# A change to a kernel

A Trainium2 kernel in raw Bass. Each change is traced through the code before it is run; then its result is given, and at the end why.

## The inputs

From the reference program:

~~~python
D_MODEL = 1024
BATCH = 1
SEQ = 256
DEPTH = 2
CTX_LEN = 256
GRID_W = 64
HEAD_DIM = 64
AXIS_DIM = HEAD_DIM // 2
ATTN_WIDTH = D_MODEL // 2
N_Q_HEADS = ATTN_WIDTH // HEAD_DIM
N_KV_HEADS = N_Q_HEADS // 4
KV_WIDTH = N_KV_HEADS * HEAD_DIM
FOURIER_WIDTH = D_MODEL // 4
FOURIER_GROUP = 64
N_FOURIER_GROUPS = FOURIER_WIDTH // FOURIER_GROUP
GMLP_WIDTH = D_MODEL // 4
GMLP_HEAD = 64
N_GMLP_HEADS = GMLP_WIDTH // GMLP_HEAD
CHUNK = 128
Q_BLOCK = 128
MIX_WIDTH = ATTN_WIDTH + FOURIER_WIDTH + GMLP_WIDTH
IN_WIDTH = ATTN_WIDTH + 2 * KV_WIDTH + FOURIER_WIDTH + 2 * GMLP_WIDTH
SPLITS = [ATTN_WIDTH, ATTN_WIDTH + KV_WIDTH, ATTN_WIDTH + 2 * KV_WIDTH,
          ATTN_WIDTH + 2 * KV_WIDTH + FOURIER_WIDTH,
          ATTN_WIDTH + 2 * KV_WIDTH + FOURIER_WIDTH + GMLP_WIDTH]
D_FF = 4 * D_MODEL
ROPE_THETA = 10000.0
EPS = 1e-6
MOBA_HEADS = 4
DIFF_HEADS = 4
DSA_HEADS = 4
DIFF_V_DIM = 2 * HEAD_DIM
IDX_HEADS = 8
IDX_DIM = 64
MOBA_BLOCK = 256
MOBA_TOPK = 3
def setup_inputs(seed=0):
    out = dict(first_inputs(seed))
    for name, value in second_inputs(seed + 1).items():
        if name != "x":
            out[name + "_2"] = value
    return out
def setup_inputs(seed=0):
    import zlib
    import numpy as np
    out = dict(_drawn_inputs(seed))
    spreads = {}
    factors = {'norm1_g': 5.821,
     'norm2_g': 3.144,
     'q_norm_g': 8.0,
     'k_norm_g': 8.0,
     'gmlp_v_g': 8.0,
     'b_spatial': 8.0,
     'q_norm_g_2': 11.096,
     'k_norm_g_2': 10.555,
     'diff_lambda_2': 3.998,
     'diff_subln_g_2': 8.0,
     'ffn_norm_g_2': 7.93}
    for name, (base, spread) in spreads.items():
        noise = np.random.default_rng([zlib.crc32(name.encode()), seed]).standard_normal(out[name].shape)
        drawn = base * np.exp(spread * noise) if base else spread * noise
        out[name] = __import__('jax').numpy.asarray(drawn.astype(out[name].dtype))
    for name, factor in factors.items():
        out[name] = (out[name] * factor).astype(out[name].dtype)
    return out
~~~

## The kernel

This version passes the check below. Parts that the changes do not touch are left out, as marked.

~~~python
from contextlib import ExitStack
import numpy as np
import concourse.bass as bass
from concourse import mybir
F32 = mybir.dt.float32
F32R = mybir.dt.float32r
BF16 = mybir.dt.bfloat16
ALU = mybir.AluOpType
ACT = mybir.ActivationFunctionType
AX = mybir.AxisListType
P = 128
D = 1024
KT = D // P
NT = 256
TT = NT // P
DH = 64
EPS = 1e-6
DEPTH = 2
# ... lines 19 to 22 left out
WIDE = KT // 2
# ... lines 24 to 34 left out
def constant_table():
# ... lines 36 to 43 left out
    norm = 1.0 / np.sqrt(NT * DH)
# ... lines 45 to 60 left out
        self.n, self.it, self.step, self.last = {}, None, {}, {}
# ... lines 62 to 67 left out
    def add(self, name, k=1):
        self.n[name] = self.n.get(name, 0) + k
    def begin(self, it, step):
        self.it, self.step, self.last = it, step, dict(self.n)
# ... lines 72 to 76 left out
        self.it, self.step = None, {}
def run_chunks(eng, n, count, per_chunk, body, tail=0, least=1):
# ... lines 79 to 96 left out
def build(nc, A, consts, out, debug=None):
    top = ExitStack()
    with top:
        def sb(name, shape, dt=F32, stack=top):
            return stack.enter_context(nc.sbuf_tensor(name, shape, dt))
        def sem(name):
            return top.enter_context(nc.semaphore(name))
        residual = sb("residual", [P, KT, 2 * NT])
        act_hi = sb("act_hi", [P, KT, NT], F32R)
        act_lo = sb("act_lo", [P, KT, NT], F32R)
# ... lines 107 to 111 left out
        for name, w in CONSTS.items():
            cols[name] = const[:, at:at + w]
            at += w
        ident, sel, mask = cols["ident"], cols["sel"], cols["mask"]
# ... lines 116 to 122 stand in the diff
        mod = sb("mod", [P, 48, 2])
        mscale = sb("mscale", [P, 2, KT, 2])
        norm_g = sb("norm_g", [P, 2, KT])
# ... lines 126 to 143 stand in the diff
            cond_raw = sb("cond_raw", [P, 4, KT, 2], stack=s)
            mod_rows = sb("mod_rows", [4, 4, CW], stack=s)
            bias_rows = sb("bias_rows", [6 * KT, P], stack=s)
        with ExitStack() as s:
# ... lines 148 to 161 left out
        with ExitStack() as s:
# ... lines 163 to 170 left out
            cos_g2 = sb("cos_g2", [P, 6, TT, DH], stack=s)
            sin_g2 = sb("sin_g2", [P, 6, TT, DH], stack=s)
# ... lines 173 to 176 left out
            with ExitStack() as s2:
                probs2 = sb("probs2", [P, 6, NT], stack=s2)
# ... lines 179 to 196 left out
        hidden = sem("hidden")
        residual_new = sem("residual_new")
# ... lines 199 to 212 left out
        params2_in = sem("params2_in")
# ... lines 214 to 226 left out
        rows_ready = sem("rows_ready")
# ... lines 228 to 247 left out
        lam_exp = sem("lam_exp")
        lam_sums = sem("lam_sums")
# ... lines 250 to 255 left out
        A_ = A
        TOTAL = [0]
        def program(ph):
            ph.load()
            ph.params(0)
            for l in range(DEPTH):
                ph.ada(l)
# ... lines 263 to 269 stand in the diff
                    ph.attend1(s)
                    ph.fourier()
# ... lines 272 to 290 stand in the diff
            ph.finish()
        PER_CHUNK = {}
        def tiles(ap, k):
            return ap.rearrange("p (k n) -> p k n", k=k)
        class Phases:
            def __init__(self, eng):
                self.e, self.n = eng, Tally()
                self.behind = ()
# ... lines 299 to 302 left out
            params2 = params
            def ada(self, l): self.chunks("ada", 24)
            def up(self, kind, count, w): self.chunks(kind, count)
            def down(self, kind, count, w, s, gate, norm_next):
                self.chunks("down", count)
                self.n.add("residual", KT)
            def chunks(self, kind, count):
                self.n.add("chunks", count)
                if kind in ("rows1", "rows2", "ada"):
                    self.n.add("drained_act", count)
                if kind == "relu2":
                    self.n.add("drained_act", count)
                    self.n.add("hidden", count)
                if kind == "silu":
# ... lines 317 to 323 stand in the diff
                self.n.add("chunks", len(plan))
                self.n.add("drained_act", len(plan))
            def attend1(self, s):
# ... lines 327 to 401 left out
        def items2():
            out = []
            for h in range(4):
                for qt in range(TT):
                    n = (qt + 1) * P
                    half = DH * (h % 2)
                    o = bank[6][half:half + DH, h // 2 * NT + qt * P:h // 2 * NT + (qt + 1) * P]
                    out.append(dict(scores=[(pair("mq", h, qt * P, n), pair("mk", h, 0, n), mask_b[:])], keys=qt + 1,
                                    v=[proj2[:, i, MV + h * DH:MV + (h + 1) * DH] for i in range(qt + 1)], o=o,
                                    done=(6, 0) if h == 3 and qt == TT - 1 else None))
            dsa = []
            for h in range(4):
                for qt in range(TT):
                    n = (qt + 1) * P
                    half = DH * (h % 2)
                    o = bank[7][half:half + DH, h // 2 * NT + qt * P:h // 2 * NT + (qt + 1) * P]
                    dsa.append(dict(scores=[(pair("sq", h, qt * P, n), pair("sk", h, 0, n), seen[:, qt, 0:n])],
                                    keys=qt + 1, o=o, done=(7, 6) if h == 3 and qt == TT - 1 else None,
                                    v=[proj2[:, i, SV + h * DH:SV + (h + 1) * DH] for i in range(qt + 1)]))
            for qt in range(TT):
                for h in range(4):
                    n = (qt + 1) * P
                    o = bank[7 - qt][:, h * P:(h + 1) * P]
                    out.append(dict(scores=[(pair("dq", 2 * h + i, qt * P, n), pair("dk", 2 * h + i, 0, n), mask_b[:])
                                            for i in range(2)],
                                    keys=qt + 1, o=o, diff=True, done=(7 - qt, ("rows", qt)) if h == 3 else None,
                                    v=[proj2[:, i, DV + h * P:DV + (h + 1) * P] for i in range(qt + 1)]))
            return out + dsa
        class Sync(Phases):
            def load(self):
                super().load()
                self.e.dma_start(rows_in[:, 0:TT, :], A_["x"][0].rearrange("(t p) n -> p t n", p=P)).then_inc(inputs_in, 16)
                self.e.dma_start(rows_in[:, TT:, :], A_["ctx"][0].rearrange("(t p) n -> p t n", p=P)).then_inc(inputs_in, 16)
# ... lines 435 to 457 left out
            def up(self, kind, count, w):
# ... lines 459 to 461 left out
                gate, up_ = (w[k][w["l"]].rearrange("(k p) n -> p k n", p=P) for k in ("w", "w2"))
# ... lines 463 to 495 left out
        class Pool(Phases):
            def load(self):
                super().load()
                nc.gpsimd.memset(ones[:], 1.0).then_inc(preset, 1)
                nc.gpsimd.memset(neg_half[:], -0.5).then_inc(preset, 1)
                for i, name in enumerate(("c", "c_ctx")):
                    src = A_["c"][0] if name == "c" else A_["c_ctx"]
                    self.e.dma_start(cond_raw[:, 0, :, i], src.rearrange("(k p) -> p k", p=P), allow_slow_non_contiguous=True).then_inc(cond_in, 16)
                self.e.wait_ge(preset, 2)
            def ada(self, l):
                if l == 0:
                    self.e.wait_ge(turned_out, 8)
                else:
                    self.e.wait_ge(residual_new, self.n("residual"))
                self.e.dma_start(bias_rows[:], A_["b_ada"][l].rearrange("(j p) -> j p", p=P)).then_inc(params_in, 16)
                super().ada(l)
            def params(self, l):
                e = self.e
                if l:
                    e.wait_ge(residual_new, self.n("residual"))
                for i, k in enumerate(("norm1_g", "norm2_g")):
                    e.dma_start(norm_g[:, i, :], A_[k][l].rearrange("(k p) -> p k", p=P), allow_slow_non_contiguous=True).then_inc(params_in, 16)
                at = 0
                for k, w in (("q_norm_g", DH), ("k_norm_g", DH), ("gmlp_v_g", 256)):
                    e.dma_start(gains1[:, at:at + w], A_[k][l:l + 1, :].broadcast_to([P, w])).then_inc(params_in, 16)
                    at += w
                e.dma_start(w_sp[:], A_["w_spatial"][l].rearrange("h p q -> p h q")).then_inc(params_in, 16)
                e.dma_start(b_sp[:], A_["b_spatial"][l].rearrange("h p -> p h"), allow_slow_non_contiguous=True).then_inc(params_in, 16)
# ... lines 524 to 543 stand in the diff
                    if step:
                        e.wait_ge(folded, 3 * n("norm") + step)
                    nc.gpsimd.tensor_tensor(o, a, b, ALU.add).then_inc(folded, 1)
                fold(0, 2, wide[:, 0:2, :], wide[:, 0:2, :], wide[:, 2:4, :])
                fold(1, 3, wide[:, 0:2, :], wide[:, 0:2, :], wide[:, 4:6, :])
                fold(2, 3, wide[:, 0:1, :], wide[:, 0:1, :], wide[:, 1:2, :])
                self.power(0, TT)
                n.add("norm", 1)
            def rows(self, plan, w, l):
                n, e = self.n, self.e
                n.add("tables", 1)
                e.wait_ge(tables_ready, n("tables"))
                r = m = 0
                for j, c in enumerate(plan):
                    n.add("drained_act", 1)
                    h = c.get("heads")
                    if h:
                        e.wait_ge(drained_act, n("drained_act"))
                        if r >= 2:
                            e.wait_ge(rows_ready, n("rows", r - 1))
                        x = h["x"]
                        nc.gpsimd.tensor_tensor(heads_of(tiles(h["a"][:, r % 2, 0:TT * h["n"] * DH], TT)), x,
                                                h["cos"].unsqueeze(2).broadcast_to([P, TT, h["n"], DH]), ALU.mult).then_inc(rope_cos, 1)
# ... lines 567 to 586 left out
        class Scalar(Phases):
# ... lines 588 to 590 left out
            def order(self, ins):
                ins.then_inc(act_order, 1)
                self.n.add("act_order", 1)
                self.e.wait_ge(act_order, self.n("act_order"))
            def split(self, k, halves=(0, 1)):
                n, e = self.n, self.e
                c = n.static("chunks") + k
                e.wait_ge(raw_loaded[c % RAW], self.loaded(c, k))
                for h in halves:
                    if 2 * c + h >= SPLIT:
                        e.wait_ge(multiplied, n("halves", 2 * k + h + 1 - SPLIT))
                    nc.scalar.copy(w_hi[:, (2 * c + h) % SPLIT, :], raw[:, c % RAW, h * 1024:(h + 1) * 1024]).then_inc(hi_ready, 1)
# ... lines 603 to 606 left out
            def stream(self, count, kind, drain, extra=None, tail=0, finish=None, early=False):
# ... lines 608 to 624 left out
            def catch_up(self):
                if self.behind:
                    self.split(1, self.behind)
                    self.behind = ()
            def load(self):
# ... lines 630 to 632 left out
                nc.scalar.activation(cond_raw[:, 1, :, :], cond_raw[:, 0, :, :], ACT.Exp, scale=-1.0).then_inc(cond_exp, 1)
# ... lines 634 to 642 left out
            def up(self, kind, count, w):
                n, e = self.n, self.e
                if kind == "relu2":
                    def drain(j, at):
                        if j >= 2:
                            e.wait_ge(hidden, n("hidden", -1))
# ... lines 649 to 655 left out
                    self.stream(count, kind, drain, dict(drained_act=1, hidden=1))
                else:
                    def drain(j, at):
                        if j >= 2:
                            e.wait_ge(hidden, n("hidden", -1))
                        ex = fa[:, j % 2, 0:NT]
                        self.order(nc.scalar.activation(ex, bank[j % 4][:, 0:NT], ACT.Exp, scale=-1.0))
                        nc.scalar.add(ex, ex, 1.0).then_inc(gate_exp, 1)
                    def finish(j, at):
                        n.add("hidden", 1)
# ... lines 666 to 668 left out
                        nc.scalar.copy(hid_hi[:, bass.ds(at, 1), :], tiles(fb[:, j % 2, 0:NT], 1)).then_inc(gate_hi, 1)
                    self.stream(count, kind, drain, dict(hidden=1, gated=1, act_order=1), finish=finish)
            def down(self, kind, count, w, s, gate, norm_next):
                n, e = self.n, self.e
                def finish(j, at):
                    if norm_next and j >= count - WIDE:
                        self.square(s, j - (count - WIDE), True)
                self.stream(count, kind, None, tail=WIDE, finish=finish, early=True)
                n.add("residual", KT)
            def square(self, s, c, updated):
                for k, w in ((2 * c, 2),) if c < WIDE - 1 else ((2 * c, 1), (2 * c + 1, 1)):
                    if updated:
# ... lines 681 to 687 stand in the diff
                        e.wait_ge(residual_new, n("residual"))
                    for c in range(WIDE):
                        self.square(s, c, False)
                self.catch_up()
                self.var0 += 1
                for k in range(KT):
                    e.wait_ge(modulated, KT * n("norm") + k + 1)
                    o, x = act_hi[:, k, :], wide[:, k, :]
                    if b == 1:
                        ins = nc.scalar.activation(o, x, ACT.Identity, bias=mod[:, 24 * which + k, s:s + 1])
                    else:
                        ins = nc.scalar.copy(o, x)
                    ins.then_inc(norm_hi, 1)
                n.add("norm", 1)
                n.add("pow", 1)
            def turn_out(self, dst, src, scale=None):
                n, e = self.n, self.e
                e.wait_ge(turned, n("turned", 1))
                if scale is None:
                    nc.scalar.copy(dst, src).then_inc(turned_out, 1)
                else:
                    nc.scalar.mul(dst, src, scale).then_inc(turned_out, 1)
                n.add("turned", 1)
            def mix_out(self, b, k):
                nc.scalar.copy(act_hi[:, k:k + 2, :], tiles(b, 2)).then_inc(mix_hi, 1)
            def rows(self, plan, w, l):
# ... lines 714 to 733 left out
                def finish(j, at):
                    if j < len(plan) and "gelu" in plan[j]:
                        e.wait_ge(gelu_in, n("gelus", 1))
                        g = gtmp[:, :, 256 * plan[j]["gelu"]:256 * (plan[j]["gelu"] + 1)]
                        nc.scalar.activation(g, g, ACT.Tanh, scale=float(np.sqrt(2 / np.pi))).then_inc(gelu_tanh, 1)
# ... lines 739 to 755 left out
            def attention(self, items, probs, probs_t):
                n, e = self.n, self.e
                s0, i0 = n.static("scores"), n.static("items")
                first = [0]
                for it in items:
                    first.append(first[-1] + len(it["scores"]))
                slots = probs.shape[1]
                def exps(j):
                    if j >= len(items):
                        return
                    for s in range(first[j], first[j + 1]):
                        width = items[j]["keys"] * P
                        e.wait_ge(max_ready, s0 + s + 1)
                        if s >= slots:
                            prev = next(x for x in range(len(items)) if first[x] <= s - slots < first[x + 1])
                            e.wait_ge(prob_turned, i0 + prev + 1)
                        nc.scalar.activation(probs[:, s % slots, 0:width], bank[s % 4][:, 0:width], ACT.Exp,
                                             bias=neg_max[:, s:s + 1], accum_out=total[:, s:s + 1]).then_inc(exped, 1)
                def out_(j):
                    done = items[j]["done"] if j >= 0 else None
                    if done and not isinstance(done[1], tuple):
                        e.wait_ge(mixed, i0 + j + 1)
                        self.mix_out(bank[done[0]][:], done[1])
                exps(0)
                exps(1)
                for j, it in enumerate(items):
                    exps(j + 2)
                    e.wait_ge(prob_turned, i0 + j + 1)
                    if j >= 3:
                        e.wait_ge(mixed, i0 + j - 2)
                    w = it["keys"]
                    nc.scalar.copy(probs_t[:, j % 3, 0:w, :], tiles(bank[4 + j % 2][:, 0:w * P], w)).then_inc(prob_t, 1)
                    out_(j - 2)
                out_(len(items) - 2)
                out_(len(items) - 1)
                n.add("scores", first[-1])
                n.add("items", len(items))
# ... lines 793 to 804 left out
            def spatial_gate(self):
                n, e = self.n, self.e
                self.turn_out(w_sp_t[:], tiles(bank[3][:], 4))
# ... lines 808 to 811 left out
            def attend2(self, l):
                n, e = self.n, self.e
                self.attention(items2(), probs2, probs_t2)
                for t in range(TT):
                    e.wait_ge(mix_full, 2 * n("gmlp") + 2 * l + t + 1)
                    self.mix_out(bank[4 + t][:], 2 + 2 * t)
                self.var0 += TT
                n.add("mix", 4)
# ... lines 820 to 826 stand in the diff
                    for t in range(TT):
                        e.wait_ge(turned, n("turned", 1))
                        for q in range(2):
# ... lines 830 to 832 left out
        class Vector(Phases):
            def order(self, ins):
                ins.then_inc(dve_order, 1)
                self.n.add("dve_order", 1)
                self.e.wait_ge(dve_order, self.n("dve_order"))
            def split(self, k, halves=(0, 1)):
                n, e = self.n, self.e
                c = n.static("chunks") + k
                for h in halves:
                    e.wait_ge(hi_ready, n("halves", 2 * k + h + 1))
                    slot = (2 * c + h) % SPLIT
                    nc.vector.tensor_tensor(w_lo[:, slot, :], raw[:, c % RAW, h * 1024:(h + 1) * 1024],
                                            w_hi[:, slot, :].bitcast(F32), ALU.subtract).then_inc(lo_ready, 1)
            def stream(self, count, drain, extra=None, tail=0, finish=None, early=False):
                n = self.n
                self.catch_up()
# ... lines 849 to 862 left out
            def catch_up(self):
                if self.behind:
                    self.split(1, self.behind)
                    self.behind = ()
            def load(self):
                n, e = self.n, self.e
                for k in range(KT):
                    e.wait_ge(turned, k + 1)
                    nc.vector.tensor_copy(residual[:, k, :], bank[k][:]).then_inc(turned_out, 1)
# ... lines 872 to 881 left out
                nc.vector.tensor_tensor(cond[:, :, 2:4], cond_raw[:, 2], cond[:, :, 0:2].bitcast(F32),
                                        ALU.subtract).then_inc(cond_ready, 1)
# ... lines 884 to 911 left out
            def up(self, kind, count, w):
                n, e = self.n, self.e
                if kind == "relu2":
# ... lines 915 to 917 left out
                    def finish(j, at):
# ... lines 919 to 922 left out
                        nc.vector.tensor_tensor(hid_lo[:, bass.ds(at * 2, 2), :], tiles(fb[:, j % 2, :], 2),
                                                hid_hi[:, bass.ds(at * 2, 2), :].bitcast(F32), ALU.subtract).then_inc(hidden, 1)
                    self.stream(count, drain, dict(drained_act=1, hidden=1, squared=1, dve_order=1), finish=finish)
                else:
                    def drain(j, at):
# ... lines 928 to 930 left out
                        self.order(nc.vector.tensor_tensor(ex, b[:, 0:NT], ex, ALU.mult))
                        nc.vector.tensor_tensor(f, b[:, NT:2 * NT], ex, ALU.mult).then_inc(gated, 1)
                    def finish(j, at):
                        f = fb[:, j % 2, 0:NT]
                        n.add("silus", 1)
                        n.add("hidden", 1)
                        n.add("gated", 1)
                        e.wait_ge(gate_hi, n("silus"))
                        nc.vector.tensor_tensor(hid_lo[:, bass.ds(at, 1), :], tiles(f, 1),
                                                hid_hi[:, bass.ds(at, 1), :].bitcast(F32), ALU.subtract).then_inc(hidden, 1)
                    self.stream(count, drain, dict(silus=1, hidden=1, gated=1, dve_order=2), finish=finish)
            def down(self, kind, count, w, s, gate, norm_next):
                n, e = self.n, self.e
                def finish(j, at):
                    c = j - (count - WIDE)
# ... lines 946 to 948 left out
                    for d in (2 * c, 2 * c + 1):
                        x = residual[:, d, s * NT:(s + 1) * NT]
                        src = tiles(bank[4 + c][:], 2)[:, d % 2, :]
                        if gate is None:
                            nc.vector.tensor_tensor(x, src, x, ALU.add).then_inc(residual_new, 1)
                        else:
# ... lines 955 to 963 stand in the diff
                e.wait_ge(rstd_ready, n("pow"))
# ... lines 965 to 970 stand in the diff
                    o, x, hi = act_lo[:, k, :], wide[:, k, :], act_hi[:, k, :].bitcast(F32)
                    if b == 1:
                        ins = nc.vector.scalar_tensor_tensor(o, x, mod[:, 24 * which + k, s:s + 1], hi, ALU.add, ALU.subtract)
                    else:
# ... lines 975 to 981 stand in the diff
                        low(k - 1)
                low(KT - 1)
                n.add("norm", 1)
            def mix_out(self, b, k):
# ... lines 986 to 988 left out
                nc.vector.tensor_tensor(act_lo[:, k:k + 2, :], tiles(b, 2), act_hi[:, k:k + 2, :].bitcast(F32),
                                        ALU.subtract).then_inc(mix_lo, 1)
# ... lines 991 to 993 left out
            def tables(self, b, cos_g, sin_g, gain):
                kinds = gain.shape[1]
                cos, sin = rope[b]
                nc.vector.tensor_tensor(cos_g[:], cos.unsqueeze(1).broadcast_to([P, kinds, TT, DH]),
                                        gain.unsqueeze(2).broadcast_to([P, kinds, TT, DH]), ALU.mult)
                axes = 2 if b == 1 else 1
                w = DH // axes // 2
                for a in range(axes):
                    for half in range(2):
                        lo, other = (2 * a + half) * w, (2 * a + 1 - half) * w
                        ins = nc.vector.tensor_tensor(
                            sin_g[:, :, :, lo:lo + w], sin[:, :, lo:lo + w].unsqueeze(1).broadcast_to([P, kinds, TT, w]),
                            gain[:, :, other:other + w].unsqueeze(2).broadcast_to([P, kinds, TT, w]), ALU.mult)
                ins.then_inc(tables_ready, 1)
            def rows(self, plan, w, l):
                n, e = self.n, self.e
                roped = [c["heads"] for c in plan if "heads" in c]
                block2 = roped[0]["block"] == 2
# ... lines 1012 to 1018 stand in the diff
                e.wait_ge(tables_ready, n("tables"))
                sines = {}
                norms = []
                def scratch_of(h, name, r):
                    return heads_of(tiles(h[name][:, r % 2, 0:TT * h["n"] * DH], TT))
                def first_half(j):
                    h, m = roped[j], n.static("head_squares") - m0
                    heads = h["n"]
                    if h["normed"]:
# ... lines 1028 to 1030 left out
                        self.order(nc.vector.tensor_reduce(v.rearrange("p (t h) -> p t h", t=TT), scratch_of(h, "sq", m), AX.X, ALU.add))
                        nc.vector.tensor_scalar(v, v, 1.0 / DH, EPS, ALU.mult, ALU.add).then_inc(var_ready, 1)
# ... lines 1033 to 1038 left out
                    if h["sin"] is None:
                        return
                    if j >= 2:
                        e.wait_ge(rows_ready, n("rows", j - 1))
# ... lines 1043 to 1058 left out
                def second_half(r):
# ... lines 1060 to 1072 left out
                    ins.then_inc(rows_ready, 1)
                def gelu_a(c, j):
# ... lines 1075 to 1080 left out
                    nc.vector.tensor_tensor(t, t, x, ALU.mult).then_inc(gelu_in, 1)
                def gelu_b(c):
# ... lines 1083 to 1089 left out
                    if g:
# ... lines 1091 to 1093 left out
                        nc.vector.tensor_scalar(v, v, 1.0 / DH, EPS, ALU.mult, ALU.add).then_inc(var_ready, 1)
                def gelu_c():
# ... lines 1096 to 1099 left out
                    nc.vector.tensor_tensor(gv, gv, gains1[:, 2 * DH:].unsqueeze(1).broadcast_to([P, TT, 256]),
                                            ALU.mult).then_inc(gates_ready, 1)
# ... lines 1102 to 1130 left out
            def index_score(self, i):
# ... lines 1132 to 1137 left out
                if h == 0:
                    ins = nc.vector.tensor_scalar(sc, relu_t[:, i % 2, 0:wd], wt, None, ALU.mult)
                else:
                    ins = nc.vector.scalar_tensor_tensor(sc, relu_t[:, i % 2, 0:wd], wt, sc, ALU.mult, ALU.add)
                ins.then_inc(logit_used, 1)
                e.wait_ge(logit_used, n("logits"))
                if h == IH - 1:
                    self.order(nc.vector.tensor_tensor(sc, sc, causal(t), ALU.add))
            def search(self, t):
                sc = score[:, t, 0:(t + 1) * P]
                self.order(nc.vector.max(best[:], sc))
                self.order(nc.vector.match_replace(sc, best[:], sc, TAKEN))
                self.round[t] += 1
# ... lines 1151 to 1157 stand in the diff
                for it in items:
                    first.append(first[-1] + len(it["scores"]))
                slots = probs.shape[1]
                def maxima(j):
                    if j >= len(items):
                        return
                    for s in range(first[j], first[j + 1]):
                        width = items[j]["keys"] * P
                        e.wait_ge(scored, s0 + s + 1)
                        nc.vector.tensor_reduce(neg_max[:, s:s + 1], bank[s % 4][:, 0:width], AX.X, ALU.max,
                                                negate=True).then_inc(max_ready, 1)
                def out_(j):
# ... lines 1170 to 1173 left out
                    elif done:
# ... lines 1175 to 1177 left out
                for j, it in enumerate(items):
                    s = first[j]
                    width = it["keys"] * P
                    a, b = probs[:, s % slots, 0:width], probs[:, (s + 1) % slots, 0:width]
# ... lines 1182 to 1188 stand in the diff
                        self.order(nc.vector.reciprocal(total[:, s:s + 1], total[:, s:s + 1]))
                        nc.vector.tensor_scalar(a, a, total[:, s:s + 1], None, ALU.mult).then_inc(prob_ready, 1)
                    maxima(j + 2)
                    if beside:
                        beside(j)
# ... lines 1194 to 1198 left out
            def attend1(self, s):
                self.attention(items1(s), probs1)
# ... lines 1201 to 1203 left out
            def spatial_gate(self):
                n, e = self.n, self.e
                e.wait_ge(spatial, n("gmlp", 1))
                for h in range(4):
                    u = gates[:, :, h * DH:(h + 1) * DH]
                    ins = nc.vector.scalar_tensor_tensor(u, tiles(bank[4][:, h * P:(h + 1) * P], TT), b_sp[:, h:h + 1], u,
                                                         ALU.add, ALU.mult)
                ins.then_inc(gates_ready, 1)
                self.mix_out(bank[5][:], 6)
                n.add("gmlp", 1)
                n.add("turned", 1)
            def params2(self, l):
                super().params2(l)
# ... lines 1217 to 1230 stand in the diff
                    x = tiles(diff_rows[:, t, :], 4)
                    v = variance[:, 8 * t:8 * t + 4]
                    if part == 0:
                        e.wait_ge(diff_drained, TT * l + t + 1)
                        self.order(nc.vector.tensor_tensor(tiles(diff_sq[:], 4), x, x, ALU.mult))
                        self.order(nc.vector.tensor_reduce(v, tiles(diff_sq[:], 4), AX.X, ALU.add))
                        nc.vector.tensor_scalar(v, v, 1.0 / (2 * DH), EPS, ALU.mult, ALU.add).then_inc(var_ready, 1)
# ... lines 1238 to 1251 stand in the diff
        class Tensor(Phases):
            def three(self, o, w, x, first):
                for i, (a, b) in enumerate(((0, 0), (0, 1), (1, 0))):
                    ins = nc.tensor.matmul(o, w[a], x[b], start=first and i == 0, stop=True, skip_group_check=True)
                return ins
            def stream(self, count, multiply, free=None, extra=None, tail=0, after=None):
                n, e = self.n, self.e
                def body(j, at):
                    if free is not None and (j >= 4 or n.it is not None):
# ... lines 1261 to 1267 left out
                    if free is not None:
# ... lines 1269 to 1272 left out
                if free is not None:
                    per[free[1]] = 1
                run_chunks(e, n, count, per, body, tail, 4 if free is not None else 1)
# ... lines 1276 to 1287 left out
            def ada(self, l):
# ... lines 1289 to 1311 left out
                nc.tensor.transpose(bank[3][:, 0:6 * KT], bias_rows[:], ident[0:6 * KT, 0:6 * KT]).then_inc(bias_turned, 1)
            def up(self, kind, count, w):
                n, e = self.n, self.e
                def multiply(j, at, h, hi, lo):
                    for k in range(4):
                        if j == 0:
                            e.wait_ge(norm_lo, KT * (n("norm") - 1) + 4 * h + k + 1)
                        x = [a[:, 4 * h + k, :] for a in (act_hi, act_lo)]
                        for t in range(2):
                            ins = self.three(tiles(bank[j % 4][:], 2)[:, t, :], [tiles(v, 4)[:, k, t * P:(t + 1) * P] for v in (hi, lo)],
                                             x, h == 0 and k == 0 and t == 0)
                    return ins
                self.stream(count, multiply, (drained_act, "drained_act") if kind == "relu2" else (gated, "gated"))
                n.add("hidden", count)
# ... lines 1326 to 1337 stand in the diff
                            ins = self.three(tiles(bank[4 + d // 2][:], 2)[:, d % 2:d % 2 + 1, :], [v[:, d * P:(d + 1) * P] for v in (hi, lo)],
                                             x, j == 0 and h == 0 and d % 2 == 0)
                        return ins
                    for k in range(4):
                        x = [a[:, 2 * count - KT + 4 * h + k, :] for a in src]
                        for t in range(2):
                            ins = self.three(tiles(bank[4 + c][:], 2)[:, t, :], [tiles(v, 4)[:, k, t * P:(t + 1) * P] for v in (hi, lo)],
                                             x, count == WIDE and h == 0 and k == 0 and t == 0)
# ... lines 1346 to 1352 stand in the diff
                        e.wait_ge(folded, 3 * (n("norm") + 1))
                    else:
                        e.wait_ge(squares, 5 * n("norm") + 3 + i)
                    for t in range(TT):
                        ins = nc.tensor.matmul(bank[0][:, t:t + 1], wide[:, k, t * P:(t + 1) * P], ones[:, 0:1],
                                               start=i == 0 and t == 0, stop=True, skip_group_check=True)
                ins.then_inc(sums, 1)
                e.wait_ge(rstd_diag, n("norm", 1))
                nc.tensor.matmul(bank[1][:, 0:NT], ones[:], diag[:].rearrange("p t n -> p (t n)"), start=True, stop=True).then_inc(rstd_wide, 1)
                n.add("norm", 1)
                n.add("pow", 1)
# ... lines 1364 to 1371 left out
            def rows(self, plan, w, l):
                n, e = self.n, self.e
                roped = [c["heads"] for c in plan if "heads" in c]
                def multiply(j, at, h, hi, lo):
                    wd = plan[j]["wd"]
                    for k in range(4):
                        if j == 0:
                            e.wait_ge(norm_lo, KT * (n("norm") - 1) + 4 * h + k + 1)
# ... lines 1380 to 1384 left out
                def after(j, at):
                    if 0 <= j - 2 < len(roped):
                        e.wait_ge(rows_ready, n("rows", 1))
# ... lines 1388 to 1403 left out
            def attention(self, items, probs, probs_t):
# ... lines 1405 to 1495 left out
            def attend2(self, l):
# ... lines 1497 to 1502 left out
                for t in range(TT):
                    e.wait_ge(rows_ready, n("rows", TT))
# ... lines 1505 to 1512 left out
            def finish(self):
                n, e = self.n, self.e
                for i in range(2):
                    e.wait_ge(residual_new, n("residual", 4 * (i - 1)))
# ... lines 1517 to 1557 left out
~~~

## The check

Each version is built for the chip and then run in the instruction-level simulator with its race detector on. The run must end, and the outputs must be finite and agree with the reference within bounds. A version can fail by a data race, a semaphore race, a deadlock, NaN or inf, wrong values, a read of memory that it has not written, or a refusal by the build. The simulator fills memory that was never written with NaN and refuses most reads of bytes that still belong to an earlier tile.

## Change 1, to the kernel above

~~~diff
--- before.py
+++ after.py
@@ -116,7 +116,7 @@
         dft_n = cols["dft_n"].rearrange("p (t n) -> p t n", t=TT)
         rope = {b: [cols[f"{f}{b}"].rearrange("p (t d) -> p t d", t=TT) for f in ("cos", "sin")] for b in (1, 2)}
         ones = sb("ones", [P, P])
-        neg_half = sb("neg_half", [P, DH])
+        neg_half = sb("neg_half", [P, 16])
         cond = sb("cond", [P, KT, P], F32R)
         k_t = sb("k_t", [P, NKV1, 2 * NT])
         v_rows = sb("v_rows", [P, 2 * TT, NKV1 * DH])
@@ -126,18 +126,18 @@
         gains1 = sb("gains1", [P, 2 * DH + 256])
         w_sp = sb("w_sp", [P, 4, P])
         b_sp = sb("b_sp", [P, 4])
-        norm2_g = sb("norm2_g", [P, 2, KT])
-        gains2 = sb("gains2", [P, 3, 2, DH])
-        lam_in = sb("lam_in", [P, 4 * DH])
-        sub_g = sb("sub_g", [P, 2 * DH])
+        norm2_g = sb("norm2_g", [P, DEPTH, 2, KT])
+        gains2 = sb("gains2", [P, DEPTH, 3, 2, DH])
+        lam_in = sb("lam_in", [P, DEPTH, 4 * DH])
+        sub_g = sb("sub_g", [P, DEPTH, 2 * DH])
         variance = sb("variance", [P, DH])
         rstd = sb("rstd", [P, DH])
         diag = sb("diag", [P, TT, P])
         ident_b = sb("ident_b", [P, P], BF16)
         mask_b = sb("mask_b", [P, P], BF16)
-        neg_max = sb("neg_max", [P, 64])
-        total = sb("total", [P, 64])
-        lam = sb("lam", [P, 8])
+        neg_max = sb("neg_max", [P, 32])
+        total = sb("total", [P, 32])
+        lam = sb("lam", [P, DEPTH, 8])
         best = sb("best", [P, 8])
         with ExitStack() as s:
             rows_in = sb("rows_in", [P, 2 * TT, D], stack=s)
@@ -263,7 +263,7 @@
                 ph.modulation(l)
                 for s in (1, 0):
                     kv_only = s == 1 and l == DEPTH - 1
-                    ph.norm(s, 1, 0, False)
+                    ph.norm(s, 1, 0, False, l)
                     ph.rows(rows1(s, kv_only), A_["w_in"], l)
                     if kv_only:
                         continue
@@ -272,19 +272,21 @@
                     ph.spatial_gate()
                     ph.down("mix", D // P // 2, dict(w=A_["w_out"], l=l), s, 16, True)
                     if debug == ("wout", l, s): return ph.finish()
-                    ph.norm(s, 1, 1, True)
+                    ph.norm(s, 1, 1, True, l)
+                    if l == DEPTH - 1:
+                        for i in range(DEPTH):
+                            ph.params2(i)
                     ph.up("relu2", FF1 // CW, dict(w=A_["w_mlp1"], l=l, base=0))
                     ph.down("hidden", FF1 // P // 2, dict(w=A_["w_mlp2"], l=l), s, 40, l == DEPTH - 1)
                     if debug == ("layer", l, s): return ph.finish()
                 if l + 1 < DEPTH:
                     ph.params(l + 1)
             for l in range(DEPTH):
-                ph.params2(l)
-                ph.norm(0, 2, 0, True)
+                ph.norm(0, 2, 0, True, l)
                 ph.rows(rows2(), A_["w_in_2"], l)
                 ph.attend2(l)
                 ph.down("mix", D // P // 2, dict(w=A_["w_out_2"], l=l), 0, None, True)
-                ph.norm(0, 2, 1, True)
+                ph.norm(0, 2, 1, True, l)
                 ph.up("silu", FF2 // P, dict(w=A_["w_gate_2"], w2=A_["w_up_2"], l=l, base=0))
                 ph.down("hidden", FF2 // P // 2, dict(w=A_["w_down_2"], l=l), 0, None, l < DEPTH - 1)
                 if debug == ("layer2", l, 0): return ph.finish()
@@ -317,7 +319,7 @@
                     self.n.add("gated", count)
                     self.n.add("hidden", count)
             def modulation(self, l): self.n.add("mod", 1)
-            def norm(self, s, b, which, summed):
+            def norm(self, s, b, which, summed, l):
                 self.n.add("norm", 1)
                 self.n.add("pow", 1)
             def rows(self, plan, w, l):
@@ -524,20 +526,18 @@
                 super().params(l)
             def params2(self, l):
                 e = self.e
-                if l:
-                    e.wait_ge(residual_new, self.n("residual"))
                 for i, k in enumerate(("attn_norm_g_2", "ffn_norm_g_2")):
-                    e.dma_start(norm2_g[:, i, :], A_[k][l].rearrange("(k p) -> p k", p=P), allow_slow_non_contiguous=True).then_inc(params2_in, 16)
+                    e.dma_start(norm2_g[:, l, i, :], A_[k][l].rearrange("(k p) -> p k", p=P), allow_slow_non_contiguous=True).then_inc(params2_in, 16)
                 for i, k in enumerate(("q_norm_g_2", "k_norm_g_2")):
-                    e.dma_start(gains2[:, :, i, :], A_[k][l:l + 1].broadcast_to([P, 3, DH])).then_inc(params2_in, 16)
-                e.dma_start(tiles(lam_in[:], 4), A_["diff_lambda_2"][l:l + 1].broadcast_to([P, 4, DH])).then_inc(params2_in, 16)
-                e.dma_start(sub_g[:], A_["diff_subln_g_2"][l:l + 1, :].broadcast_to([P, P])).then_inc(params2_in, 16)
+                    e.dma_start(gains2[:, l, :, i, :], A_[k][l:l + 1].broadcast_to([P, 3, DH])).then_inc(params2_in, 16)
+                e.dma_start(tiles(lam_in[:, l], 4), A_["diff_lambda_2"][l:l + 1].broadcast_to([P, 4, DH])).then_inc(params2_in, 16)
+                e.dma_start(sub_g[:, l], A_["diff_subln_g_2"][l:l + 1, :].broadcast_to([P, P])).then_inc(params2_in, 16)
                 self.n.add("params", 1)
             def power(self, at, w):
                 self.e.wait_ge(var_ready, self.n("pow", 1))
                 nc.gpsimd.tensor_tensor(rstd[:, at:at + w], variance[:, at:at + w], neg_half[:, 0:w], ALU.pow).then_inc(rstd_ready, 1)
                 self.n.add("pow", 1)
-            def norm(self, s, b, which, summed):
+            def norm(self, s, b, which, summed, l):
                 n, e = self.n, self.e
                 def fold(step, squared_, o, a, b):
                     e.wait_ge(squares, 5 * n("norm") + squared_)
@@ -681,7 +681,7 @@
                         self.e.wait_ge(residual_new, self.n("residual", k + w))
                     nc.scalar.activation(wide[:, k:k + w, :], residual[:, k:k + w, s * NT:(s + 1) * NT],
                                          ACT.Square).then_inc(squares, 1)
-            def norm(self, s, b, which, summed):
+            def norm(self, s, b, which, summed, l):
                 n, e = self.n, self.e
                 if not summed:
                     if n.static("residual"):
@@ -820,7 +820,7 @@
             def params2(self, l):
                 super().params2(l)
                 self.e.wait_ge(lam_sums, l + 1)
-                nc.scalar.activation(lam[:, 2:4], lam[:, 0:2], ACT.Exp).then_inc(lam_exp, 1)
+                nc.scalar.activation(lam[:, l, 2:4], lam[:, l, 0:2], ACT.Exp).then_inc(lam_exp, 1)
             def finish(self):
                 n, e = self.n, self.e
                 for i in range(2):
@@ -955,9 +955,11 @@
                             nc.vector.scalar_tensor_tensor(x, src, mod[:, gate + d, s:s + 1], x, ALU.mult, ALU.add).then_inc(residual_new, 1)
                 self.stream(count, None, None, WIDE, finish, True)
                 n.add("residual", KT)
-            def norm(self, s, b, which, summed):
-                n, e = self.n, self.e
-                self.catch_up()
+            def norm(self, s, b, which, summed, l):
+                n, e = self.n, self.e
+                if len(self.behind) > 1:
+                    self.split(1, (0,))
+                    self.behind = (1,)
                 e.wait_ge(sums, n("norm", 1))
                 nc.vector.tensor_scalar(variance[:, 0:TT], bank[0][:, 0:TT], 1.0 / D, EPS, ALU.mult, ALU.add).then_inc(var_ready, 1)
                 n.add("pow", 1)
@@ -965,6 +967,7 @@
                 for t in range(TT):
                     ins = nc.vector.tensor_scalar(diag[:, t, :], ident, rstd[:, t:t + 1], None, ALU.mult)
                 ins.then_inc(rstd_diag, 1)
+                self.catch_up()
                 e.wait_ge(rstd_wide, n("norm", 1))
                 def low(k):
                     e.wait_ge(norm_hi, KT * n("norm") + k + 1)
@@ -975,7 +978,7 @@
                         ins = nc.vector.tensor_tensor(o, x, hi, ALU.subtract)
                     ins.then_inc(norm_lo, 1)
                 for k in range(KT):
-                    scale = mscale[:, which, k, s:s + 1] if b == 1 else norm2_g[:, which, k:k + 1]
+                    scale = mscale[:, which, k, s:s + 1] if b == 1 else norm2_g[:, l, which, k:k + 1]
                     nc.vector.scalar_tensor_tensor(wide[:, k, :], residual[:, k, s * NT:(s + 1) * NT], scale, bank[1][:, 0:NT],
                                                    ALU.mult, ALU.mult).then_inc(modulated, 1)
                     if k:
@@ -1012,7 +1015,7 @@
                 k0 = n.static("drained_act")
                 m0 = n.static("head_squares")
                 if block2:
-                    self.tables(2, cos_g2, sin_g2, gains2[:].rearrange("p i k d -> p (i k) d"))
+                    self.tables(2, cos_g2, sin_g2, gains2[:, l].rearrange("p i k d -> p (i k) d"))
                 else:
                     self.tables(1, cos_g1, sin_g1, tiles(gains1[:, 0:2 * DH], 2))
                 n.add("tables", 1)
@@ -1151,7 +1154,7 @@
                 if self.round[t] == TOPK // 8:
                     self.order(nc.vector.tensor_scalar(sc, sc, TAKEN / 2, MASKED, ALU.is_gt, ALU.mult))
                     nc.vector.tensor_tensor(seen[:, t, 0:(t + 1) * P], sc, causal(t), ALU.add).then_inc(seen_ready, 1)
-            def attention(self, items, probs, beside=None):
+            def attention(self, items, probs, beside=None, l=0):
                 n, e = self.n, self.e
                 s0, i0 = n.static("scores"), n.static("items")
                 first = [0]
@@ -1182,7 +1185,7 @@
                     e.wait_ge(exped, s0 + first[j + 1])
                     if it.get("diff"):
                         self.order(nc.vector.reciprocal(total[:, s:s + 2], total[:, s:s + 2]))
-                        self.order(nc.vector.tensor_tensor(total[:, s + 1:s + 2], total[:, s + 1:s + 2], lam[:, 4:5], ALU.mult))
+                        self.order(nc.vector.tensor_tensor(total[:, s + 1:s + 2], total[:, s + 1:s + 2], lam[:, l, 4:5], ALU.mult))
                         self.order(nc.vector.tensor_scalar(b, b, total[:, s + 1:s + 2], None, ALU.mult))
                         nc.vector.scalar_tensor_tensor(a, a, total[:, s:s + 1], b, ALU.mult, ALU.subtract).then_inc(prob_ready, 1)
                     else:
@@ -1217,14 +1220,14 @@
                 n, e = self.n, self.e
                 self.layer2 = l
                 e.wait_ge(params2_in, 96 * (l + 1))
-                lv = lam_in[:].rearrange("p (a b d) -> p a b d", a=2, b=2)
+                lv = lam_in[:, l].rearrange("p (a b d) -> p a b d", a=2, b=2)
                 self.order(nc.vector.tensor_tensor(lv[:, :, 0, :], lv[:, :, 0, :], lv[:, :, 1, :], ALU.mult))
-                nc.vector.tensor_reduce(lam[:, 0:2], lv[:, :, 0, :], AX.X, ALU.add).then_inc(lam_sums, 1)
+                nc.vector.tensor_reduce(lam[:, l, 0:2], lv[:, :, 0, :], AX.X, ALU.add).then_inc(lam_sums, 1)
                 e.wait_ge(lam_exp, l + 1)
                 init = 0.8 - 0.6 * float(np.exp(-0.3 * l))
-                self.order(nc.vector.tensor_tensor(lam[:, 4:5], lam[:, 2:3], lam[:, 3:4], ALU.subtract))
-                self.order(nc.vector.tensor_scalar(lam[:, 4:5], lam[:, 4:5], init, None, ALU.add))
-                self.order(nc.vector.tensor_scalar(sub_g[:], sub_g[:], 1.0 - init, None, ALU.mult))
+                self.order(nc.vector.tensor_tensor(lam[:, l, 4:5], lam[:, l, 2:3], lam[:, l, 3:4], ALU.subtract))
+                self.order(nc.vector.tensor_scalar(lam[:, l, 4:5], lam[:, l, 4:5], init, None, ALU.add))
+                self.order(nc.vector.tensor_scalar(sub_g[:, l], sub_g[:, l], 1.0 - init, None, ALU.mult))
             def attend2(self, l):
                 n, e = self.n, self.e
                 def norm_rows(t, part):
@@ -1238,14 +1241,14 @@
                         return
                     self.power()
                     self.order(nc.vector.tensor_tensor(x, x, rstd[:, 8 * t:8 * t + 4].unsqueeze(2).broadcast_to([P, 4, P]), ALU.mult))
-                    nc.vector.tensor_tensor(x, x, sub_g[:].unsqueeze(1).broadcast_to([P, 4, P]), ALU.mult).then_inc(rows_ready, 1)
+                    nc.vector.tensor_tensor(x, x, sub_g[:, l].unsqueeze(1).broadcast_to([P, 4, P]), ALU.mult).then_inc(rows_ready, 1)
                 def beside(j):
                     if j < TOPK // 8:
                         self.search(1)
                     for k, (t, part) in {18: (0, 0), 19: (0, 1), 20: (1, 0), 21: (1, 1)}.items():
                         if j == k:
                             norm_rows(t, part)
-                self.attention(items2(), probs2, beside)
+                self.attention(items2(), probs2, beside, l)
                 n.add("rows", TT)
                 for t in range(TT):
                     self.mix_out(bank[4 + t][:], 2 + 2 * t)
@@ -1326,12 +1329,15 @@
             def down(self, kind, count, w, s, gate, norm_next):
                 n, e = self.n, self.e
                 src = (act_hi, act_lo) if kind == "mix" else (hid_hi, hid_lo)
+                last_hidden = KT if gate is None else KT // 2
                 def multiply(j, at, h, hi, lo):
                     if j == 0 and kind == "mix":
                         e.wait_ge(mix_lo, n("mix", h - 1))
-                    elif j == 0 and h == 0:
+                    c = j - (count - WIDE)
+                    if kind == "hidden" and h == 0 and j == 0:
+                        e.wait_ge(hidden, n("hidden", 1 - last_hidden))
+                    if kind == "hidden" and h == 0 and c == 0:
                         e.wait_ge(hidden, n("hidden"))
-                    c = j - (count - WIDE)
                     if c < 0:
                         x = [a[:, bass.ds(at * 2 + h, 1), :] for a in src]
                         for d in range(KT):
@@ -1346,7 +1352,7 @@
                     return ins
                 self.stream(count, multiply, tail=WIDE)
                 n.add("residual", KT)
-            def norm(self, s, b, which, summed):
+            def norm(self, s, b, which, summed, l):
                 n, e = self.n, self.e
                 for i, k in enumerate((0, KT - 2, KT - 1)):
                     if i == 0:
~~~

### Trace

**Step 1. The diff, hunk by hunk.**
- `neg_half` shrinks to 16 columns. `norm2_g`, `gains2`, `lam_in`, `sub_g` and `lam` gain a `DEPTH` axis. `neg_max` and `total` shrink to 32 columns.
- `program`: `norm` receives `l`. Both `params2(i)` calls move to just after the last block-1 norm. The call at the head of the block-2 loop goes.
- Pool `params2`: the `residual_new` wait goes and the destinations are indexed by `l`; the semaphore is still `params2_in`.
- Scalar: `lam[:, l, ...]`, and the `norm` signature.
- Vector `norm`: half of the pending split stays at the top, the rest goes after `rstd_diag`; `norm2_g[:, l, ...]`.
- Vector `rows`, `attention`, `params2` and `attend2`: `gains2`, `lam`, `lam_in` and `sub_g` indexed by `l`.
- Tensor `down`: one full `hidden` wait becomes a partial wait at j = 0 and a full one at c = 0.

**Step 2. Small tables.** Does any index pass 32? `items2` gives 8 items with one score, 8 diff items with two, and 8 dsa items with one: 8 + 16 + 8 = 32, so s runs 0 to 31. The largest diff pair is s = 22, 23. `neg_max[:, s:s + 1]` therefore fits exactly. `items1` is left out; 8 query heads by 2 query tiles would be 16. `neg_half[:, 0:w]` needs w ≤ 16. The printed widths are TT = 2 in the norm and 4 per diff row tile. The GMLP group has 2 × 4 = 8 values. The call for head groups is left out. The memset still covers `neg_half[:]`.

**Step 3. Shapes and space.** `gains2[:, l]` is [P, 3, 2, DH], which suits `"p i k d -> p (i k) d"`. `gains2[:, l, :, i, :]` is [P, 3, DH], matching the broadcast source. `tiles(lam_in[:, l], 4)` is [P, 4, 64]. `sub_g[:, l]` is [P, 128]. `norm2_g[:, l, which, k:k + 1]` is [P, 1]. All are legal operands. Growth is 64 + 1536 + 1024 + 512 + 32 − 448 = 2720 bytes per partition; the total cannot be formed because many allocations are left out.

**Step 4. Where params2 now runs.** At l = 1, s = 1 `kv_only` continues, so only s = 0 reaches the new loop: params2(0), then params2(1), once each. Vector waits `lam_exp` for l + 1, Scalar waits `lam_sums` for l + 1. Vector sums 0, Scalar exps 0, Vector finishes 0, then the same for 1. No cycle. `lam[:, l, 2:4]` is written by Scalar before Vector reads it after `lam_exp`. Block-2 norm reads `norm2_g` after Vector has passed the wait at l = 1, i.e. 192. `self.layer2 = l` is now 1 throughout block 2; no printed line reads it, so nothing is concluded there.

**Step 5. Vector's postponed split.** Can it close a cycle or skip a half? `split(1, (0,))` waits `hi_ready` for half 0, and `catch_up` then does half 1. Scalar does its `catch_up` after its squares and before `modulated`, so neither half needs anything Vector gives later than `rstd_diag`. `norm` adds no "chunks", so `c` is the same in both calls. The `w_lo` slot is free because Scalar's `multiplied` wait precedes `hi_ready`. If `behind` holds one half, the first branch is skipped and `catch_up` takes it. If it holds two, they must be (0, 1); the setting line is left out.

**Step 6. The partial hidden wait.** Chunks with c < 0 read tiles `at * 2 + h`, at most 2·count − 9. The c ≥ 0 chunks read the last 8. For silu one increment covers one tile, so n − 8 is needed and the wait asks n + 1 − 8 = n − 7. For relu2 one increment covers two tiles, so n − 4 is needed and n − 3 is asked. `hid_lo` and the increment come from one engine in order, and the subtraction reads `hid_hi`, so both are covered. The full wait comes at c = 0, h = 0, before the last tiles. Banks: `down` writes 4 to 7, while `up` still drains 0 to 3. No collision.

**Step 7. params2_in.** Pool issues six DMAs for i = 0: two norms, two gains, `lam_in`, `sub_g`, each `.then_inc(params2_in, 16)`, total 96. With the deleted `if l: e.wait_ge(residual_new, ...)`, the six for i = 1 follow at once, for a ceiling of 192. Nothing between them waits.

Vector for l = 0 does `e.wait_ge(params2_in, 96 * (l + 1))`, that is 96, then multiplies in place in `lam_in[:, 0]` and scales `sub_g[:, 0]`. Does 96 mean that the first six landed? The value can be made of any of 192 increments. With engine-wise increments of set 1 filling in for set 0, the wait passes with `lam_in[:, 0]` or `sub_g[:, 0]` still in flight. The Trainium skill's DMA page, on why a DMA increments by 16, states exactly this: two DMAs in flight on one semaphore let a threshold pass early. Its section on two DMAs through one engine adds that sharing a queue does not order completion.

Did the earlier version have the fault? There, set 1 was issued only after Pool saw the first block-2 layer's `residual_new`, which came after Vector had passed 96. The block-2 layer that lay between the two `params2` calls, with the removed wait at its end, was what separated the two sets.

**Step 8. Does another line rescue it?** Vector's printed `params2` has no other wait before `lv` is read, and each engine walks the same program. Pool's next wait in program order comes after all twelve DMAs. Vector's preceding `norm` waits (`sums`, `hi_ready`, `rstd_ready`, `rstd_wide`, `norm_hi`) concern Pool only through work issued before those DMAs. The wait at 192 for l = 1 is sound, but it comes after `lam_in[:, 0]` and `sub_g[:, 0]` are used. Nothing closes the suspicion.

**Step 9. Weighing.** The indices, the partial `hidden` wait and the split hold on the printed lines. `params2_in` at 96 can be met by increments of either set of DMAs, whatever the schedule. The underlying unordered read of `lam_in[:, 0]` is the same fault seen as data, but the ambiguous wait comes first. The forecast is a semaphore race. The remaining doubt is whether the detector treats transfers of one queue as completing in order.

Verdict before the run: it fails with a semaphore race (chance of passing: 22 in 100).

### Result

The version failed with a semaphore race.

~~~text
SemaphoreRace: DVE (I-6214) waits for semaphore $129 params2_in >= 96, which can be met by Pool (I-1332) (incremented it to 16), Pool (I-1333) (incremented it to 32), Pool (I-1334) (incremented it to 48), Pool (I-1335) (incremented it to 64), Pool (I-1336) (incremented it to 80), Pool (I-1337) (incremented it to 96) and also by Pool (I-1338) (incremented it to 112), Pool (I-1339) (incremented it to 128), Pool (I-1340) (incremented it to 144), Pool (I-1341) (incremented it to 160), Pool (I-1342) (incremented it to 176), Pool (I-1343) (incremented it to 192): on hardware the wait may pass after either.
~~~

## Trying a fix

Step 7 found it: DVE's 96 on `params2_in` can be met by Pool I-1332 to I-1337 or I-1338 to I-1343. A wait for all 192 cures both sets without restoring Pool's wait. Step 4's early `self.layer2 = 1` would matter only if a left-out line reads it; block 2's norm can set it.

~~~diff
--- before.py
+++ after.py
@@ -958,4 +958,6 @@
             def norm(self, s, b, which, summed, l):
                 n, e = self.n, self.e
+                if b == 2:
+                    self.layer2 = l
                 if len(self.behind) > 1:
                     self.split(1, (0,))
@@ -1219,6 +1221,5 @@
                 super().params2(l)
                 n, e = self.n, self.e
-                self.layer2 = l
-                e.wait_ge(params2_in, 96 * (l + 1))
+                e.wait_ge(params2_in, 96 * DEPTH)
                 lv = lam_in[:, l].rearrange("p (a b d) -> p a b d", a=2, b=2)
                 self.order(nc.vector.tensor_tensor(lv[:, :, 0, :], lv[:, :, 0, :], lv[:, :, 1, :], ALU.mult))
~~~

Twelve DMAs of 16 give exactly 192, so the wait can be met only when all have landed. Pool issues them with no wait between, so no cycle arises. `self.layer2` again follows the layer before block 2's rows and attention. The new risk is a fault the first message hid: the shortened `hidden` wait, the split order or a count in left-out lines. Each held on the printed lines, which leaves passing likely. Chance of passing: 85 in 100.

The patched version passed the check.

The run confirms that a wait for all twelve DMAs removes the ambiguity; the patched version was not run on a chip. The fault is cured. Layer 0 now also waits for layer 1's six DMAs, an independence that one semaphore per layer would keep. The move of `self.layer2 = l` was a guess at left-out readers, so its need is not proven.

## Why change 1 failed

The rule that decides the case is on the Trainium skill's DMA page: DMAs in flight that share one semaphore let a partial threshold pass early, and queue order does not order completion. Before the change, a block-2 layer lay between the two `params2` calls, and Pool's `residual_new` wait behind it held layer 1's DMAs until Vector had done block-2 work that follows its first `params2_in` wait. A chip would be exposed too, since the tables could be read before they land; not run.

The trace in hindsight. Step 7 decided the case, and its counts hold. Recounted and agreeing: 32 score columns, 2720 bytes of growth, and the partial `hidden` waits at n − 7 and n − 3.

The result settles the doubt in step 9: the detector does not take transfers of one queue as completing in order. The patched version keeps the small tables, the split halves and the partial `hidden` wait, so those doubts close for the check. Steps 2 and 5 rested in part on left-out lines (the width for head groups, the setting of `behind`). The patched version sets `self.layer2` per layer in block 2, so its run does not show whether the value 1 throughout would have done harm.

To carry over. When a change removes a wait between two groups of DMAs that increment one semaphore, recheck every threshold below the combined total. Such a threshold shows that its group has landed only if the other group's increments are ordered after the wait, or after the increments that the wait counts. Otherwise wait for the full sum of both groups, or give each group its own semaphore.
